# A change to a kernel

A Trainium2 kernel in raw Bass. Each change is traced through the code before it is run; then its result is given, and at the end why.

## The inputs

From the reference program:

~~~python
D_MODEL = 1024
BATCH = 1
SEQ = 1024
DEPTH = 1
N_META = 16
HG_HEADS = 8
HG_DK = 128
HG_DV = D_MODEL // HG_HEADS
HG_KWIDTH = HG_HEADS * HG_DK
HG_VWIDTH = HG_HEADS * HG_DV
CHUNK = 64
SUB = 16
POOL_WINDOWS = (2, 4, 8, 16)
POOL_GROUPS = len(POOL_WINDOWS)
POOL_WIDTH = D_MODEL
POOL_GDIM = POOL_WIDTH // POOL_GROUPS
EPS = 1e-6
IN_SIZES = (HG_KWIDTH, HG_KWIDTH, HG_VWIDTH, HG_VWIDTH, POOL_WIDTH, POOL_WIDTH, D_MODEL, D_MODEL)
IN_COLS = sum(IN_SIZES)
kernel_name = 'hybrid_hgrn2_pool_block'
_drawn_inputs = setup_inputs
def setup_inputs(seed: int = 0) -> dict:
    key = jax.random.key(seed)
    ks = jax.random.split(key, 13)
    nrm = jax.random.normal
    d = D_MODEL
    f32 = jnp.float32
    return {
        'x': nrm(ks[0], (BATCH, SEQ, d), f32),
        'meta_tokens': nrm(ks[1], (N_META, d), f32),
        'norm_w': 1.0 + 0.02 * nrm(ks[2], (DEPTH, d), f32),
        'w_in': nrm(ks[3], (DEPTH, d, IN_COLS), f32) * d ** -0.5,
        'b_in': 0.01 * nrm(ks[4], (DEPTH, IN_COLS), f32),
        'lb_logits': 0.1 * nrm(ks[5], (DEPTH + 1, HG_KWIDTH), f32),
        'hg_norm_w': 1.0 + 0.02 * nrm(ks[6], (DEPTH, HG_VWIDTH), f32),
        'pool_w': nrm(ks[7], (DEPTH, POOL_GROUPS, POOL_GDIM, POOL_GDIM), f32) * POOL_GDIM ** -0.5,
        'pool_scale': 1.0 + 0.02 * nrm(ks[8], (DEPTH, POOL_WIDTH), f32),
        'w_down_hg': nrm(ks[9], (DEPTH, HG_VWIDTH, d), f32) * HG_VWIDTH ** -0.5,
        'w_down_pool': nrm(ks[10], (DEPTH, POOL_WIDTH, d), f32) * POOL_WIDTH ** -0.5,
        'w_out': nrm(ks[11], (DEPTH, d, d), f32) * d ** -0.5,
        'final_norm_w': 1.0 + 0.02 * nrm(ks[12], (d,), f32),
    }
def setup_inputs(seed=0):
    import zlib
    import numpy as np
    out = dict(_drawn_inputs(seed))
    spreads = {}
    factors = {'meta_tokens': 4.583,
     'norm_w': 3.662,
     'b_in': 6.119,
     'hg_norm_w': 8.0,
     'pool_scale': 8.0,
     'final_norm_w': 2.89}
    for name, (base, spread) in spreads.items():
        noise = np.random.default_rng([zlib.crc32(name.encode()), seed]).standard_normal(out[name].shape)
        drawn = base * np.exp(spread * noise) if base else spread * noise
        out[name] = jnp.asarray(drawn.astype(out[name].dtype))
    for name, factor in factors.items():
        out[name] = (out[name] * factor).astype(out[name].dtype)
    return out
~~~

## The kernel

This version passes the check below. Parts that the changes do not touch are left out, as marked.

~~~python
from contextlib import ExitStack
import concourse.bass as bass
from concourse import mybir
ALU = mybir.AluOpType
ACT = mybir.ActivationFunctionType
AX = mybir.AxisListType
F32 = mybir.dt.float32
F32R = mybir.dt.float32r
U8 = mybir.dt.uint8
ds = bass.ds
P = 128
D = 1024
NK = D // P
SEQ = 1024
META = 16
L = META + SEQ
HEADS = 8
CHUNKS = SEQ // P
LEVELS = 7
HALF = 512
WINDOWS = (2, 4, 8, 16)
EPS = 1e-6
Q, F, V, G, U, PG, MH, MP = range(8)
WITH_META = ((0, 348), (348, 346), (694, 346))
# ... lines 25 to 30 stand in the diff
def stream_order():
    order = []
    for j in range(HEADS):
        order += [("in", 8 * F + j), ("in", 8 * V + j), ("in", 8 * Q + j)]
        if j:
# ... lines 36 to 49 left out
def first_unit(j):
    return 0 if isinstance(j, int) and j == 0 else j * 10 - 2
def first_block(j):
    return 0 if isinstance(j, int) and j == 0 else j * 4 - 1
class Steps:
    def __init__(self, eng, sem):
        self.eng, self.sem, self.base, self.n = eng, sem, 0, 0
    def mark(self, instruction):
        instruction.then_inc(self.sem, 1)
        self.n += 1
    def settle(self):
        self.eng.wait_ge(self.sem, self.base + self.n)
    def enter(self, i, i0, per):
        self.start = self.base + self.n
        self.base, self.n = (i - i0) * per + self.start, 0
    def leave(self, per, times):
        assert self.n == per, (self.n, per)
        self.base, self.n = self.start + per * times, 0
def hybrid_block(nc, x, meta, norm_w, wstream, pool_w, b_in, lb_logits, hg_norm_w, pool_scale, final_norm_w, out):
    names = ExitStack()
# ... lines 70 to 76 stand in the diff
            "state_done", "o_mm", "o_squared", "o_mean", "o_rstd", "o_normed", "o_tr", "a_done", "gate_done",
            "smp_stored0", "smp_stored1", "part_made", "part_stored0", "part_stored1",
            "pooled_done", "pgate_done", "pw_loaded", "pw_hi_done", "pw_lo_done", "c_done",
            "spill_loaded0", "spill_loaded1", "merged_done",
            "fnw_loaded", "xr_loaded0", "xr_loaded1", "z_done", "z_squared", "z_mean", "z_rstd",
            "row_done", "row_stored0", "row_stored1", "vec_step", "act_step",
        ]
        S = {n: names.enter_context(nc.semaphore(n)) for n in sem_names}
        here = [16512]
        def at(name, shape, dtype, offset=None):
            size = 4 if dtype != U8 else 1
            for n in shape[1:]:
                size *= n
            if offset is None:
                offset = here[0]
                here[0] += (size + 31) // 32 * 32
            return nc.alloc_sbuf_tensor_at(name, shape, dtype, offset=offset), offset
        h_hi, _ = at("h_hi", [P, NK, L], F32R)
        h_lo, _ = at("h_lo", [P, NK, L], F32R)
        a_hi, a_hi_at = at("a_hi", [P, NK, SEQ], F32R)
        a_lo, a_lo_at = at("a_lo", [P, NK, SEQ], F32R)
        raw, _ = at("raw", [P, 2, D], F32)
        w_hi, _ = at("w_hi", [P, 2, D], F32R)
        w_lo, _ = at("w_lo", [P, 2, D], F32R)
        bias, _ = at("bias", [P, 8, 8], F32)
        cur, _ = at("cur", [P, 3, 8], F32)
        lb, _ = at("lb", [P, HEADS], F32)
        one_minus_lb, _ = at("one_minus_lb", [P, HEADS], F32)
        hgw, _ = at("hgw", [P, HEADS], F32)
        psc, _ = at("psc", [P, NK], F32)
        logits, _ = at("logits", [P, 2, HEADS], F32)
        lexp, _ = at("lexp", [P, 2, HEADS], F32)
        lmax, _ = at("lmax", [P, HEADS], F32)
        x_ss, _ = at("x_ss", [P, 16], F32)
        x_ms, _ = at("x_ms", [P, 16], F32)
        x_rs, _ = at("x_rs", [P, 16], F32)
        o_ss, _ = at("o_ss", [P, CHUNKS], F32)
        o_ms, _ = at("o_ms", [P, CHUNKS], F32)
        o_rs, _ = at("o_rs", [P, CHUNKS], F32)
        minus_half, _ = at("minus_half", [P, 16], F32)
        ones, _ = at("ones", [P, 8], F32)
        ident, _ = at("ident", [P, P], F32)
        top = here[0]
        fg, _ = at("fg", [P, L], F32)
        sn, _ = at("sn", [P, L], F32)
        qr, _ = at("qr", [P, SEQ], F32)
        vt, _ = at("vt", [P, L], F32)
        gt, _ = at("gt", [P, SEQ], F32)
        gs, _ = at("gs", [P, HALF], F32)
        qt, _ = at("qt", [P, SEQ], F32)
        kt, _ = at("kt", [P, L], F32)
        tree, _ = at("tree", [P, L], F32)
        vv, _ = at("vv", [P, SEQ], F32)
        vm, _ = at("vm", [META, P], F32)
# ... lines 131 to 138 stand in the diff
        last = 4 * (NK - 1) * SEQ
        att, _ = at("att", [P, SEQ], F32, a_hi_at + last)
        ek, _ = at("ek", [P, SEQ], F32, a_lo_at + last)
        xin, _ = at("xin", [P, 3, D], F32, a_hi_at)
        nw, _ = at("nw", [P, D], F32, a_hi_at + 12288)
        hrow, _ = at("hrow", [P, 2, D], F32, a_hi_at + 16384)
        xsq, _ = at("xsq", [P, D], F32, a_hi_at + 24576)
        here[0] = top
        sm, _ = at("sm", [P, 2, HALF], F32)
        yb, _ = at("yb", [P, 2, HALF], F32)
        part, _ = at("part", [P, 2, HALF], F32)
        here[0] = top
        uu, _ = at("uu", [P, 2, L], F32)
        pool_a, _ = at("pool_a", [P, L], F32)
        pool_b, _ = at("pool_b", [P, L], F32)
        p_hi, _ = at("p_hi", [P, 2, SEQ], F32R)
        p_lo, _ = at("p_lo", [P, 2, SEQ], F32R)
        pg, _ = at("pg", [P, 2, SEQ], F32)
        pgs, _ = at("pgs", [P, HALF], F32)
        mx, _ = at("mx", [P, 2, HALF], F32)
        pw, _ = at("pw", [P, 512], F32)
        pw_hi, _ = at("pw_hi", [P, 512], F32R)
        pw_lo, _ = at("pw_lo", [P, 512], F32R)
# ... lines 162 to 164 left out
        sp_in, _ = at("sp_in", [P, 2, HALF], F32)
        pt_in, _ = at("pt_in", [P, 2, HALF], F32)
        mg, _ = at("mg", [P, 2, HALF], F32)
        wo0_hi, _ = at("wo0_hi", [P, NK, HALF], F32R)
        wo0_lo, _ = at("wo0_lo", [P, NK, HALF], F32R)
        assert here[0] <= 229368, here[0]
        zz, _ = at("zz", [P, CHUNKS, HALF], F32, a_hi_at + 16384)
        z1, _ = at("z1", [P, 2, HALF], F32, a_lo_at + 16384)
        xr, _ = at("xr", [P, 2, HALF], F32, a_lo_at + 20480)
        ob, _ = at("ob", [P, 2, HALF], F32, a_lo_at + 24576)
        fnw, _ = at("fnw", [P, D], F32, a_lo_at + 28672)
        row, _ = at("row", [P, 2, D], F32, yp_at)
        z_ss, _ = at("z_ss", [P, 2, CHUNKS], F32, yp_at + 8192)
        z_ms, _ = at("z_ms", [P, CHUNKS], F32, yp_at + 8320)
        z_rs, _ = at("z_rs", [P, CHUNKS], F32, yp_at + 8352)
        zsq, _ = at("zsq", [P, HALF], F32, yp_at + 8448)
        wo1_hi = a_hi[:, :, :].rearrange("p k t -> p (k t)")[:, 0:NK * HALF].rearrange("p (k n) -> p k n", k=NK)
        wo1_lo = a_lo[:, :, :].rearrange("p k t -> p (k t)")[:, 0:NK * HALF].rearrange("p (k n) -> p k n", k=NK)
        acc = [names.enter_context(nc.psum_tensor(f"acc{n}", [P, HALF], F32)) for n in range(4)]
        lev = names.enter_context(nc.psum_tensor("lev", [P, HALF], F32))
        misc = [names.enter_context(nc.psum_tensor(f"misc{n}", [P, HALF], F32)) for n in range(2)]
# ... lines 186 to 199 left out
        def level_view(t, m, h):
            return t.rearrange("p (b h j) -> p b h j", h=2, j=1 << m)[:, :, h, :]
# ... lines 202 to 210 left out
        def _(sp):
            sp.dma_start(xin[0:META, 0, :], meta[:, :]).then_inc(x_loaded[0], 16)
# ... lines 213 to 216 left out
            for i in range(3, CHUNKS + 1):
                sp.wait_ge(S["h_row"], i - 2)
# ... lines 219 to 229 left out
        def _(pool):
            steps = Steps(pool, S["pool_step"])
            steps.mark(pool.memset(ident[:, :], 0.0))
            steps.mark(pool.memset(minus_half[:, :], -0.5))
            steps.mark(pool.memset(ones[:, :], 1.0))
# ... lines 235 to 260 stand in the diff
            with pool.Fori(0, HEADS - 1) as r:
                o_rstd(r)
            def store_smp(n, u):
                for h in range(2):
                    pool.wait_ge(S["acc_read"], u + h + 1)
# ... lines 266 to 271 left out
            with pool.Fori(0, NK) as n:
                for h in range(2):
                    pool.wait_ge(S["part_made"], n * 2 + (h + 1))
                    pool.dma_start(part_dram[n, h], part[:, h, :]).then_inc(part_stored[h], 16)
            for h in range(2):
                pool.wait_ge(part_stored[h], 16 * NK)
                pool.wait_ge(smp_stored[h], 16 * NK)
# ... lines 279 to 282 left out
            pool.wait_ge(S["c_done"], 16)
# ... lines 284 to 288 left out
            with pool.Fori(1, NK) as n:
                for h in range(2):
                    pool.wait_ge(S["merged_done"], n * 2 + (h - 1))
                    load_spills(n, h)
            pool.wait_ge(S["acc_done"], U_OUT)
            pool.dma_start(fnw[:, :], final_norm_w[0:1, :].to_broadcast([P, D])).then_inc(S["fnw_loaded"], 16)
# ... lines 295 to 312 left out
        def _(act):
# ... lines 314 to 316 left out
            for dst, src in params:
                act.dma_start(dst, src).then_inc(S["params_loaded"], 16)
            act.dma_start(nw[:, :], norm_w[0:1, :].to_broadcast([P, D])).then_inc(S["norm_row_loaded"], 16)
            def split_hi(b, slot, free, dst=None, left=None):
                if left is not None:
                    act.wait_ge(S["acc_read"], left)
                act.wait_ge(raw_loaded[slot], b * 8 + (16 - 8 * slot))
                after(act, S["acc_done"], free)
                src = raw[:, slot, :] if dst is None else raw[:, slot, :].rearrange("p (k n) -> p k n", k=2)
                act.activation(w_hi[:, slot, :] if dst is None else dst, src, ACT.Copy).then_inc(S["w_hi_ready"], 1)
            def square_x(i):
                rows = tile_of(i)[0]
# ... lines 329 to 331 left out
                act.activation(xsq[0:rows, :], xin[0:rows, i % 3, :], ACT.Square,
                               accum_out=x_ss[0:rows, i:i + 1]).then_inc(S["x_squared"], 1)
            def h_high(i):
                rows, col = tile_of(i)
                act.wait_ge(S["h_tr"], i + 1)
                for q in range(2):
# ... lines 338 to 345 stand in the diff
            h_high(0)
            square_x(2)
            h_high(1)
# ... lines 349 to 356 stand in the diff
                    one = ds(m, 1) if not isinstance(m, int) else slice(m, m + 1)
                    steps.mark(act.activation(cur[:, row:row + 1, :], bias[:, one, :], ACT.Copy, scale=scale))
                copied(0, n, 1.0)
                if negate:
                    copied(1, n, -1.0)
                if before is not None:
                    copied(2, before, 1.0)
                steps.settle()
            def leave(u, bank, dst, n, func, part=None, row=0):
# ... lines 366 to 380 stand in the diff
            def leave_g(r, u, k):
                after(act, S["a_done"], r * 2)
                after(act, S["gate_done"], r * 2 + k)
                leave(u + 8 + k, BANKS10[8 + k], gt[:, k * HALF:(k + 1) * HALF], HALF, ACT.Identity, G, 2)
                act.activation(gs[:, :], acc[BANKS10[8 + k]][:, :], ACT.Sigmoid, bias=cur[:, 2, G:G + 1]) \
                    .then_inc(S["acc_read"], 1)
            def leave_gm(n, u, banks):
                act.wait_ge(S["acc_read"], u)
                biases(n, HEADS - 1)
                for h in range(2):
                    after(act, smp_stored[h], 16 * n)
                    leave(u + h, banks[h], gm[:, h, :], HALF, ACT.Sigmoid, MP) \
                        .then_inc(S["acc_read"], 1)
            def copy_v(r):
# ... lines 395 to 397 left out
                act.activation(vm[:, :], small[0:META, VM], ACT.Copy).then_inc(S["v_copied"], 1)
            def copy_k(r):
                act.wait_ge(S["k_tr"], r + 1)
                for q in range(2):
                    act.activation(ek[:, q * HALF:(q + 1) * HALF], misc[q][:, :], ACT.Copy)
                act.activation(km[:, :], small[0:META, KM], ACT.Copy).then_inc(S["k_copied"], 1)
            def square_o(r):
                act.wait_ge(S["o_mm"], r + 1)
                for q in range(2):
                    ins = act.activation(ek[:, q * HALF:(q + 1) * HALF], misc[q][:, :], ACT.Square)
# ... lines 408 to 420 stand in the diff
                split_hi(b + 1, 0, u, left=u)
# ... lines 422 to 431 stand in the diff
                leave_q(u, 1, BANKS10)
                split_hi(b + 4, 1, u + 8)
                leave_g(r, u, 0)
                square_o(r)
# ... lines 436 to 457 left out
            def mix_body(n, free):
# ... lines 459 to 461 left out
                for h in range(2):
                    after(act, S["part_made"], free + h)
                    leave(u + h, h, sm[:, h, :], HALF, ACT.Sigmoid, MH).then_inc(S["acc_read"], 1)
                split_hi(b + 2, 0, u + 2)
                for h in range(2):
                    leave(u + 2 + h, 2 + h, yb[:, h, :], HALF, ACT.Copy).then_inc(S["acc_read"], 1)
# ... lines 468 to 472 left out
            for h in range(2):
                act.wait_ge(part_stored[h], 16 * NK)
                act.wait_ge(smp_stored[h], 16 * NK)
            def pool_body(g):
# ... lines 477 to 480 left out
                for k in range(3):
                    c0, n = WITH_META[k]
                    leave(u + k, BANKS14[k], uu[:, 0, c0:c0 + n], n, ACT.Identity, U) \
                        .then_inc(S["acc_read"], 1)
                split_hi(b + 2, 0, u + 3)
                for k in range(3):
                    c0, n = WITH_META[k]
                    leave(u + 3 + k, BANKS14[3 + k], uu[:, 1, c0:c0 + n], n, ACT.Identity, U, 2) \
                        .then_inc(S["acc_read"], 1)
                split_hi(b + 3, 1, u + 6)
                act.wait_ge(S["pw_loaded"], g * 16 + 16)
                act.activation(pw_hi[:, :], pw[:, :], ACT.Copy).then_inc(S["pw_hi_done"], 1)
                after(act, S["c_done"], g * 4)
                for k in range(4):
# ... lines 495 to 500 left out
                    act.activation(pgs[:, :], acc[BANKS14[6 + k]][:, :], ACT.Sigmoid, bias=cur[:, row, PG:PG + 1]) \
                        .then_inc(S["acc_read"], 1)
                for k in range(4):
                    after(act, S["c_done"], g * 4 + (k - 1))
                    leave(u + 10 + k, BANKS14[10 + k], mx[:, k % 2, :], HALF, ACT.Copy).then_inc(S["acc_read"], 1)
# ... lines 506 to 510 left out
            act.wait_ge(S["c_done"], 16)
            def down_block(n, bank, split):
                split()
                for h in range(2):
                    after(act, S["merged_done"], n * 2 + (h - 1))
                    leave(n * 2 + (U_DOWN + h), bank + h, yp[:, h, :], HALF, ACT.Copy).then_inc(S["acc_read"], 1)
            down_block(0, 0, lambda: split_hi(BLK_DOWN + 1, 1, U_DOWN))
            down_block(1, 2, lambda: split_hi(BLK_DOWN + 2, 0, U_DOWN + 2))
            with act.Fori(1, NK // 2 - 1) as i:
# ... lines 520 to 530 stand in the diff
                if v:
                    act.wait_ge(S["z_squared"], v)
                src = zz[:, t, :] if n == 0 else z1[:, t % 2, :]
                act.activation(zsq[:, :], src, ACT.Square, accum_out=z_ss[:, n, t:t + 1]).then_inc(S["z_squared"], 1)
            for q in range(4):
                split_hi(BLK_OUT + 4 + q, q % 2, U_OUT, wo1_hi[:, 2 * q:2 * q + 2, :])
            act.wait_ge(S["merged_done"], 2 * NK)
            for v in range(2 * CHUNKS):
                after(act, S["z_done"], v - 1)
                leave(U_OUT + v, v % 4, ob[:, v % 2, :], HALF, ACT.Copy).then_inc(S["acc_read"], 1)
                if v:
                    square_z(v - 1)
            square_z(2 * CHUNKS - 1)
        @block.tensor
        def _(pe):
            def three(out_ap, lhs, rhs, first, final):
                pairs = ((lhs[0], rhs[0]), (lhs[0], rhs[1]), (lhs[1], rhs[0]))
# ... lines 548 to 558 stand in the diff
                if part == 1:
                    ins.then_inc(S["acc_done"], 1)
            def unit(u, bank, slot, rhs, cols):
                for part in range(2):
                    half_unit(u, bank, slot, rhs, cols, part)
            def weights(b):
                pe.wait_ge(S["w_lo_ready"], b + 1)
            def h_transposes(i):
                rows = tile_of(i)[0]
                pe.wait_ge(S["h_row"], i + 1)
                after(pe, S["h_lo_done"], i - 1)
                for k in range(NK):
                    o = (k % 4) * P
                    ins = pe.transpose(h_banks[i % 2][k // 4][:, o:o + rows], hrow[0:rows, i % 2, k * P:(k + 1) * P],
                                       ident[0:rows, 0:rows])
                ins.then_inc(S["h_tr"], 1)
            def v_transposes(r):
                pe.wait_ge(S["acc_read"], first_unit(r) + 6)
# ... lines 577 to 580 left out
                pe.transpose(small[0:META, VM], vt[:, 0:META], ident[:, :]).then_inc(S["v_tr"], 1)
            def diagonal(r):
                pe.wait_ge(S["prepared"], r + 1)
                pe.wait_ge(S["v_copied"], r + 1)
                for c in range(CHUNKS):
                    pe.matmul(small[:, c:c + 1], ek[:, c * P:(c + 1) * P], ones[:, 0:1], start=True, stop=True)
# ... lines 587 to 595 stand in the diff
                pe.wait_ge(S["level_done"], r * LEVELS + LEVELS)
                after(pe, S["a_done"], r * 2)
                for c in range(CHUNKS):
                    pe.transpose(misc[c // 4][:, (c % 4) * P:(c % 4 + 1) * P],
                                 kt[:, META + c * P:META + (c + 1) * P], ident[:, :])
                pe.transpose(small[0:META, KM], kt[:, 0:META], ident[:, :]).then_inc(S["k_tr"], 1)
            def k_times_v(r):
                pe.wait_ge(S["k_copied"], r + 1)
                pe.matmul(small[:, KVM], km[:, :], vm[:, :], start=True, stop=True)
                for c in range(CHUNKS - 1):
                    s = slice(c * P, (c + 1) * P)
                    ins = pe.matmul(misc[c // 4][:, (c % 4) * P:(c % 4 + 1) * P], ek[:, s], vv[:, s],
                                    start=True, stop=True)
                ins.then_inc(S["kv_mm"], 1)
            def outputs(r):
                pe.wait_ge(S["state_done"], r + 1)
                for c in range(CHUNKS):
# ... lines 613 to 615 left out
                    ins = pe.matmul(dst, att[:, s], vv[:, s], start=False, stop=True)
                ins.then_inc(S["o_mm"], 1)
            def o_transposes(r, v_next):
# ... lines 619 to 621 left out
                for c in range(CHUNKS):
                    ins = pe.transpose(misc[c // 4][:, (c % 4) * P:(c % 4 + 1) * P], on[:, c * P:(c + 1) * P],
                                       ident[:, :])
                ins.then_inc(S["o_tr"], 1)
# ... lines 626 to 636 stand in the diff
                elif pos == 16:
                    k_times_v(r)
                elif pos == 18:
                    outputs(r)
# ... lines 641 to 655 stand in the diff
                    for k, c in enumerate(cols):
                        for part in range(2):
                            stage(2 * (u0 + k) + part, j - 1, o_before)
                            if k == 0 and part == 0:
                                weights(b + blk)
# ... lines 661 to 685 left out
            with pe.Fori(0, 4) as g:
# ... lines 687 to 693 left out
                for k in range(4):
                    o, c0 = k // 2, (k % 2) * HALF
                    pe.wait_ge(S["acc_read"], u + (8 + k))
                    for i in range(2):
                        w = slice(i * 256 + o * P, i * 256 + (o + 1) * P)
# ... lines 699 to 718 stand in the diff
        @block.vector
# ... lines 720 to 731 stand in the diff
                dve.tensor_scalar(x_ms[0:rows, i:i + 1], x_ss[0:rows, i:i + 1], 1.0 / D, EPS, ALU.mult, ALU.add) \
                    .then_inc(S["x_mean"], 1)
            def h_row(i):
                rows = tile_of(i)[0]
                dve.wait_ge(S["x_rstd"], i + 1)
                after(dve, S["h_tr"], i - 1)
                dve.scalar_tensor_tensor(hrow[0:rows, i % 2, :], xin[0:rows, i % 3, :], x_rs[0:rows, i:i + 1],
                                         nw[0:rows, :], ALU.mult, ALU.mult).then_inc(S["h_row"], 1)
            def h_low(i):
                rows, col = tile_of(i)
                dve.wait_ge(S["h_hi_done"], i + 1)
                for q in range(2):
                    src = h_banks[i % 2][q][:, :].rearrange("p (k t) -> p k t", k=4)[:, :, 0:rows]
                    ks, ts = slice(4 * q, 4 * q + 4), slice(col, col + rows)
                    ins = dve.tensor_tensor(h_lo[:, ks, ts], src, h_hi[:, ks, ts].bitcast(F32), ALU.subtract)
                ins.then_inc(S["h_lo_done"], 1)
            def split_lo(b, slot, dst=None, hi=None):
                dve.wait_ge(S["w_hi_ready"], b + 1)
                src = raw[:, slot, :]
                if dst is None:
                    dst, hi = w_lo[:, slot, :], w_hi[:, slot, :]
                else:
                    src = src.rearrange("p (k n) -> p k n", k=2)
# ... lines 755 to 772 stand in the diff
            steps.mark(dve.reciprocal(lmax[:, :], lmax[:, :]))
            steps.settle()
# ... lines 775 to 786 stand in the diff
            def diagonal():
                data = small[:, 0:CHUNKS].rearrange("p (c o) -> p c o", o=1).to_broadcast([P, CHUNKS, P])
                keep = dmask[:, :].rearrange("p (o t) -> p o t", o=1).to_broadcast([P, CHUNKS, P])
                steps.mark(dve.copy_predicated(att[:, :].rearrange("p (c t) -> p c t", t=P), keep, data))
            def level(r, m):
                now, x0 = tree_at(m)
                up, _ = tree_at(m + 1)
                pairs = now if m <= 3 else now[:, x0:]
                pairs = pairs.rearrange("p (b h) -> p b h", h=2)
                dve.wait_ge(S["level_mm"], r * LEVELS + m + 1)
                steps.mark(dve.tensor_tensor(up, pairs[:, :, 0], pairs[:, :, 1], ALU.mult))
                j = 1 << m
                if m == 0:
                    diagonal()
                    steps.settle()
                keys = kt[:, :] if m <= 3 else kt[:, META:L]
# ... lines 803 to 811 stand in the diff
                    .then_inc(S["level_done"], 1)
                steps.settle()
            def states(r):
                dve.wait_ge(S["kv_mm"], r + 1)
                decay, _ = tree_at(LEVELS)
                steps.mark(dve.tensor_copy(st[:, 0:P], small[:, KVM]))
                for c in range(CHUNKS - 1):
                    steps.settle()
                    ins = dve.scalar_tensor_tensor(st[:, (c + 1) * P:(c + 2) * P], st[:, c * P:(c + 1) * P],
# ... lines 821 to 824 left out
                ins.then_inc(S["state_done"], 1)
            def normalise_o(r):
# ... lines 827 to 831 left out
                for q in range(2):
                    rs = o_rs[:, 4 * q:4 * q + 4].rearrange("p (c o) -> p c o", o=1).to_broadcast([P, 4, P])
                    ins = dve.tensor_tensor(on[:, q * HALF:(q + 1) * HALF].rearrange("p (c d) -> p c d", d=P),
                                            misc[q][:, :].rearrange("p (c d) -> p c d", d=P), rs, ALU.mult)
                ins.then_inc(S["o_normed"], 1)
            def gate(r, u, k):
                dve.wait_ge(S["acc_read"], u + (9 + k))
# ... lines 839 to 841 left out
            def gated_o(r):
                dve.wait_ge(S["gate_done"], r * 2 + 2)
                dve.wait_ge(S["o_tr"], r + 1)
                for q in range(2):
# ... lines 846 to 850 left out
                    dve.tensor_tensor(a_hi[:, ds(r, 1), s], o, g, ALU.mult)
                    steps.mark(dve.tensor_tensor(pr, o, g, ALU.mult))
                    steps.settle()
                    dve.tensor_tensor(a_lo[:, ds(r, 1), s], pr, a_hi[:, ds(r, 1), s].bitcast(F32), ALU.subtract) \
# ... lines 855 to 860 stand in the diff
                split_lo(b + 1, 0)
                level(r, 0)
                if o_before:
                    gated_o(r - 1)
                level(r, 1)
                level(r, 2)
                split_lo(b + 2, 1)
                level(r, 3)
                level(r, 4)
                level(r, 5)
# ... lines 871 to 876 stand in the diff
                gate(r, u, 1)
            PER_HEAD = 3 + 1 + 2 * LEVELS + (CHUNKS - 1) + 1 + 2
            head_body(1, False)
            with dve.Fori(2, HEADS) as j:
                steps.enter(j, 2, PER_HEAD)
                head_body(j, True)
            steps.leave(PER_HEAD, HEADS - 2)
            r, u, b = HEADS - 1, first_unit(HEADS), first_block(HEADS)
            prepare(r)
            split_lo(b + 1, 0)
# ... lines 887 to 906 left out
            def mix_body(n, stored):
# ... lines 908 to 910 left out
                for h in range(2):
                    dve.wait_ge(S["acc_read"], u + (3 + h))
                    after(dve, part_stored[h], stored)
                    dve.tensor_tensor(part[:, h, :], sm[:, h, :], yb[:, h, :], ALU.mult).then_inc(S["part_made"], 1)
# ... lines 915 to 917 left out
            def pooled(g, k, u):
                w, src = WINDOWS[g], uu[:, k, :]
                dve.wait_ge(S["acc_read"], u + 3 * (k + 1))
# ... lines 921 to 936 left out
            def pool_gate(g, k, u):
                dve.wait_ge(S["acc_read"], u + 7 + k)
# ... lines 939 to 942 left out
            for g in range(4):
# ... lines 944 to 958 left out
                for k in range(4):
                    n, s = 2 * g + k // 2, slice((k % 2) * HALF, (k % 2 + 1) * HALF)
                    dve.wait_ge(S["acc_read"], u + 11 + k)
# ... lines 962 to 967 left out
                    dve.tensor_tensor(a_lo[:, n, s], tmp, a_hi[:, n, s].bitcast(F32), ALU.subtract) \
                        .then_inc(S["c_done"], 1)
            def merge(n, h):
                dve.wait_ge(S["acc_read"], n * 2 + (U_DOWN + h + 1))
                dve.wait_ge(spill_loaded[h], n * 32 + 32)
                s = slice(META + h * HALF, META + (h + 1) * HALF)
                one, hh = ds(n, 1), slice(h, h + 1)
                steps.mark(dve.tensor_tensor(mg[:, hh, :], yp[:, hh, :], sp_in[:, hh, :], ALU.mult))
                steps.settle()
                dve.tensor_tensor(h_hi[:, one, s], mg[:, hh, :], pt_in[:, hh, :], ALU.add)
                steps.mark(dve.tensor_tensor(mg[:, hh, :], mg[:, hh, :], pt_in[:, hh, :], ALU.add))
                steps.settle()
                dve.tensor_tensor(h_lo[:, one, s], mg[:, hh, :], h_hi[:, one, s].bitcast(F32), ALU.subtract) \
                    .then_inc(S["merged_done"], 1)
            PER_PAIR = 8
            with dve.Fori(0, NK // 2 - 1) as i:
                steps.enter(i, 0, PER_PAIR)
                for s in range(2):
                    split_lo(i * 2 + (BLK_DOWN + s + 1), 1 - s)
                    for h in range(2):
# ... lines 988 to 1000 stand in the diff
            def z_of(v):
                n, t = divmod(v, CHUNKS)
                return zz[:, t, :] if n == 0 else z1[:, t % 2, :]
            def add_residual(v):
                dve.wait_ge(S["acc_read"], U_OUT + v + 1)
# ... lines 1006 to 1008 left out
            def finish_rows(t):
# ... lines 1010 to 1017 left out
                for n in range(2):
                    s = slice(n * HALF, (n + 1) * HALF)
                    ins = dve.scalar_tensor_tensor(row[:, t % 2, s], z_of(n * CHUNKS + t), z_rs[:, one], fnw[:, s],
                                                   ALU.mult, ALU.mult)
                ins.then_inc(S["row_done"], 1)
# ... lines 1023 to 1062 left out
~~~

## The check

Each version is built for the chip and then run in the instruction-level simulator with its race detector on. The run must end, and the outputs must be finite and agree with the reference within bounds. A version can fail by a data race, a semaphore race, a deadlock, NaN or inf, wrong values, a read of memory that it has not written, or a refusal by the build. The simulator fills memory that was never written with NaN and refuses most reads of bytes that still belong to an earlier tile.

## Change 1, to the kernel above

~~~diff
--- before.py
+++ after.py
@@ -25,6 +25,7 @@
 NO_META = ((META, HALF), (META + HALF, HALF))
 BLK_TAIL, BLK_MIX, BLK_POOL, BLK_DOWN, BLK_OUT, BLKS = 36, 40, 56, 72, 80, 88
 U_TAIL, U_MIX, U_POOL, U_DOWN, U_OUT, UNITS = 88, 96, 128, 184, 200, 216
+LEVEL_AT = (2, 4, 7, 9, 10, 12, 13)
 BANKS8 = (0, 1, 2, 3, 0, 1, 2, 3)
 BANKS10 = (0, 1, 2, 0, 1, 2, 0, 1, 2, 3)
 BANKS14 = (0, 1, 2, 3, 0, 1, 2, 3, 0, 1, 2, 0, 1, 3)
@@ -70,7 +71,7 @@
     with names:
         sem_names = [
             "params_loaded", "norm_row_loaded", "x_loaded0", "x_loaded1", "x_loaded2", "raw_loaded0", "raw_loaded1",
-            "lb_shifted", "lb_exp", "consts_made", "masks_made", "pool_step",
+            "lb_shifted", "lb_exp", "consts_made", "masks_made", "masks_spread", "pool_step",
             "x_squared", "x_mean", "x_rstd", "h_row", "h_tr", "h_hi_done", "h_lo_done",
             "w_hi_ready", "w_lo_ready", "acc_done", "acc_read",
             "prepared", "v_tr", "v_copied", "level_mm", "level_done", "k_tr", "k_copied", "kv_mm",
@@ -131,8 +132,9 @@
         km, _ = at("km", [META, P], F32)
         st, st_at = at("st", [P, SEQ], F32)
         on, _ = at("on", [P, SEQ], F32, st_at)
-        prod, _ = at("prod", [P, HALF], F32)
-        mask, _ = at("mask", [P, LEVELS, HALF], U8)
+        prod, prod_at = at("prod", [P, HALF], F32)
+        mask1, _ = at("mask1", [P, LEVELS - 1, 64], F32, prod_at)
+        mask, _ = at("mask", [P, LEVELS - 1, HALF], U8)
         dmask, _ = at("dmask", [P, P], U8)
         gm, _ = at("gm", [P, 2, HALF], F32)
         assert here[0] <= 229368, here[0]
@@ -235,26 +237,27 @@
             steps.settle()
             pool.affine_select(out=ident[:, :], in_=ident[:, :], compare_op=ALU.not_equal, fill=1.0, base=0,
                                pattern=[[-1, P]], channel_multiplier=1).then_inc(S["consts_made"], 1)
+            steps.mark(pool.memset(mask1[:, :, :], 1.0))
+            steps.settle()
+            for m in range(LEVELS - 1):
+                w, per = 2 << m, 64 >> m
+                view = mask1[:, m, :].rearrange("p (b j) -> p b j", b=per)
+                steps.mark(pool.affine_select(out=view, in_=view, compare_op=ALU.is_ge, fill=0.0, base=0,
+                                              pattern=[[-w, per], [0, 1 << m]], channel_multiplier=1))
+            steps.settle()
+            for m in range(LEVELS - 1):
+                w, per = 2 << m, 64 >> m
+                view = mask1[:, m, :].rearrange("p (b j) -> p b j", b=per)
+                steps.mark(pool.affine_select(out=view, in_=view, compare_op=ALU.is_ge, fill=0.0, base=(1 << m) - 1,
+                                              pattern=[[w, per], [0, 1 << m]], channel_multiplier=-1))
+            steps.settle()
+            pool.wait_ge(S["consts_made"], 1)
+            pool.tensor_copy(dmask[:, :], ident[:, :]).then_inc(S["masks_made"], 1)
             for i in range(CHUNKS + 1):
                 rows = tile_of(i)[0]
                 pool.wait_ge(S["x_mean"], i + 1)
                 pool.tensor_tensor(x_rs[0:rows, i:i + 1], x_ms[0:rows, i:i + 1], minus_half[0:rows, 0:1],
                                    ALU.pow).then_inc(S["x_rstd"], 1)
-            pool.wait_ge(S["consts_made"], 1)
-            pool.tensor_copy(dmask[:, :], ident[:, :]).then_inc(S["masks_made"], 1)
-            for m in range(LEVELS):
-                w, per = 2 << m, 64 >> m
-                steps.mark(pool.memset(prod[:, :], 1.0))
-                steps.settle()
-                view = prod[:, :].rearrange("p (c b j) -> p c b j", c=CHUNKS, b=per)
-                steps.mark(pool.affine_select(out=view, in_=view, compare_op=ALU.is_ge, fill=0.0, base=0,
-                                              pattern=[[0, CHUNKS], [-w, per], [0, 1 << m]], channel_multiplier=1))
-                steps.settle()
-                steps.mark(pool.affine_select(out=view, in_=view, compare_op=ALU.is_ge, fill=0.0, base=(1 << m) - 1,
-                                              pattern=[[0, CHUNKS], [w, per], [0, 1 << m]], channel_multiplier=-1))
-                steps.settle()
-                pool.tensor_copy(mask[:, m, :], prod[:, :]).then_inc(S["masks_made"], 1)
-                pool.wait_ge(S["masks_made"], m + 2)
             def o_rstd(r):
                 pool.wait_ge(S["o_mean"], r + 1)
                 pool.tensor_tensor(o_rs[:, :], o_ms[:, :], minus_half[:, 0:CHUNKS], ALU.pow).then_inc(S["o_rstd"], 1)
@@ -338,8 +341,6 @@
                     src = h_banks[i % 2][q][:, :].rearrange("p (k t) -> p k t", k=4)[:, :, 0:rows]
                     ins = act.activation(h_hi[:, 4 * q:4 * q + 4, col:col + rows], src, ACT.Copy)
                 ins.then_inc(S["h_hi_done"], 1)
-            act.wait_ge(S["lb_shifted"], 1)
-            act.activation(lexp[:, :, :], lexp[:, :, :], ACT.Exp).then_inc(S["lb_exp"], 1)
             square_x(0)
             split_hi(0, 0, 0)
             square_x(1)
@@ -349,8 +350,8 @@
             split_hi(1, 1, 0)
             for i in range(3, CHUNKS + 1):
                 square_x(i)
-                h_high(i - 1)
-            h_high(CHUNKS)
+                if i < CHUNKS:
+                    h_high(i - 1)
             act.wait_ge(S["params_loaded"], 64)
             def biases(n, before=None, negate=False):
                 def copied(row, m, scale):
@@ -366,15 +367,14 @@
                 act.wait_ge(S["acc_done"], u + 1)
                 b = 0.0 if part is None else cur[:, row, part:part + 1]
                 return act.activation(dst, acc[bank][:, 0:n], func, bias=b)
-            def leave_f(u, k):
+            def leave_f(u, k, bank):
                 c0, n = WITH_META[k]
-                leave(u + k, BANKS10[k], fg[:, c0:c0 + n], n, ACT.Sigmoid, F)
-                act.activation(sn[:, c0:c0 + n], acc[BANKS10[k]][:, 0:n], ACT.Sigmoid, bias=cur[:, 1, F:F + 1],
+                leave(u, bank, fg[:, c0:c0 + n], n, ACT.Sigmoid, F)
+                act.activation(sn[:, c0:c0 + n], acc[bank][:, 0:n], ACT.Sigmoid, bias=cur[:, 1, F:F + 1],
                                scale=-1.0).then_inc(S["acc_read"], 1)
-            def leave_v(u, k, banks):
+            def leave_v(u, k, bank):
                 c0, n = WITH_META[k]
-                leave(u + 3 + k, banks[3 + k], vt[:, c0:c0 + n], n, ACT.Identity, V) \
-                    .then_inc(S["acc_read"], 1)
+                leave(u, bank, vt[:, c0:c0 + n], n, ACT.Identity, V).then_inc(S["acc_read"], 1)
             def leave_q(u, k, banks):
                 leave(u + 6 + k, banks[6 + k], qr[:, k * HALF:(k + 1) * HALF], HALF, ACT.Identity, Q) \
                     .then_inc(S["acc_read"], 1)
@@ -408,13 +408,21 @@
                 ins.then_inc(S["o_squared"], 1)
             biases(0, negate=True)
             for k in range(3):
-                leave_f(0, k)
-            split_hi(2, 0, 3)
-            for k in range(3):
-                leave_v(0, k, BANKS8)
+                leave_f(2 * k, k, BANKS8[2 * k])
+                leave_v(2 * k + 1, k, BANKS8[2 * k + 1])
+                if k == 0:
+                    h_high(CHUNKS - 1)
+                    h_high(CHUNKS)
+                    act.wait_ge(S["lb_shifted"], 1)
+                    act.activation(lexp[:, :, :], lexp[:, :, :], ACT.Exp).then_inc(S["lb_exp"], 1)
+            split_hi(2, 0, 5)
             split_hi(3, 1, 6)
             for k in range(2):
                 leave_q(0, k, BANKS8)
+            act.wait_ge(S["masks_made"], 1)
+            src = mask1[:, :, :].rearrange("p m (o t) -> p m o t", o=1).to_broadcast([P, LEVELS - 1, CHUNKS, 64])
+            act.activation(mask[:, :, :].rearrange("p m (c t) -> p m c t", c=CHUNKS), src, ACT.Copy) \
+                .then_inc(S["masks_spread"], 1)
             def head_body(j):
                 r, u, b = j - 1, first_unit(j), first_block(j)
                 copy_v(r)
@@ -422,10 +430,10 @@
                 biases(j, r, negate=True)
                 act.wait_ge(S["level_done"], r * LEVELS + 1)
                 for k in range(3):
-                    leave_f(u, k)
+                    leave_f(u + k, k, BANKS10[k])
                 split_hi(b + 2, 1, u + 3)
                 for k in range(3):
-                    leave_v(u, k, BANKS10)
+                    leave_v(u + 3 + k, k, BANKS10[3 + k])
                 split_hi(b + 3, 0, u + 6)
                 leave_q(u, 0, BANKS10)
                 copy_k(r)
@@ -520,11 +528,17 @@
                 for s in range(2):
                     down_block(i * 2 + s, 2 * s,
                                lambda: split_hi(i * 2 + (BLK_DOWN + s + 1), 1 - s, i * 4 + (U_DOWN + 2 * s)))
-            down_block(NK - 2, 0, lambda: split_hi(BLK_OUT - 1, 1, U_OUT - 4))
-            def split_out():
-                for q in range(4):
-                    split_hi(BLK_OUT + q, q % 2, 0, wo0_hi[:, 2 * q:2 * q + 2, :])
-            down_block(NK - 1, 2, split_out)
+            def split_out(q):
+                split_hi(BLK_OUT + q, q % 2, 0, wo0_hi[:, 2 * q:2 * q + 2, :])
+            def split_last():
+                split_hi(BLK_OUT - 1, 1, U_OUT - 4)
+                split_out(0)
+                split_out(1)
+            def split_rest():
+                split_out(2)
+                split_out(3)
+            down_block(NK - 2, 0, split_last)
+            down_block(NK - 1, 2, split_rest)
             def square_z(v):
                 n, t = divmod(v, CHUNKS)
                 act.wait_ge(S["z_done"], v + 1)
@@ -548,11 +562,13 @@
                 for n, (a, b) in enumerate(pairs):
                     ins = pe.matmul(out_ap, a, b, start=first and n == 0, stop=final and n == 2)
                 return ins
-            def half_unit(u, bank, slot, rhs, cols, part):
+            def half_unit(u, bank, slot, rhs, cols, part, late=None):
                 c0, n = cols
                 if part == 0:
                     after(pe, S["acc_read"], u - 2)
                 for k in range(4 * part, 4 * part + 4):
+                    if late is not None and k == late[0]:
+                        pe.wait_ge(late[1], late[2])
                     w = slice(k * P, (k + 1) * P)
                     ins = three(acc[bank][:, 0:n], (w_hi[:, slot, w], w_lo[:, slot, w]),
                                 (rhs[0][:, k, c0:c0 + n], rhs[1][:, k, c0:c0 + n]), k == 0, k == NK - 1)
@@ -587,9 +603,10 @@
             def level(r, m):
                 if m:
                     pe.wait_ge(S["level_done"], r * LEVELS + m)
+                rows = P if m < LEVELS - 1 else P // 2
                 for c in range(CHUNKS):
                     q = level_view(qt[:, c * P:(c + 1) * P], m, 1)
-                    ins = pe.matmul(lev[:, c * 64:(c + 1) * 64], kt[:, META + c * P:META + (c + 1) * P], q,
+                    ins = pe.matmul(lev[0:rows, c * 64:(c + 1) * 64], kt[:, META + c * P:META + c * P + rows], q,
                                     start=True, stop=True)
                 ins.then_inc(S["level_mm"], 1)
             def k_transposes(r):
@@ -626,11 +643,11 @@
             def stage(pos, r, o_before):
                 if pos == 0:
                     v_transposes(r)
-                elif pos in (1, 3, 5, 7, 9, 11, 13):
-                    if pos == 1:
+                elif pos in LEVEL_AT:
+                    if pos == LEVEL_AT[0]:
                         diagonal(r)
-                    level(r, pos // 2)
-                elif pos == 2 and o_before:
+                    level(r, LEVEL_AT.index(pos))
+                elif pos == 3 and o_before:
                     o_transposes(r - 1, True)
                 elif pos == 15:
                     k_transposes(r)
@@ -641,15 +658,17 @@
             hs, aa = (h_hi, h_lo), (a_hi, a_lo)
             head_blocks = ((0, WITH_META), (3, WITH_META), (6, NO_META), (8, NO_META))
             pe.wait_ge(S["consts_made"], 1)
-            for blk, (u0, cols) in enumerate(head_blocks[:3]):
-                for k, c in enumerate(cols):
-                    if blk == 0:
-                        for i in ((0, 1, 2, 3), (4, 5, 6), (7, 8))[k]:
-                            h_transposes(i)
-                        pe.wait_ge(S["h_lo_done"], (4, 7, 9)[k])
+            for k, cols in enumerate(WITH_META):
+                for i in ((0, 1, 2, 3), (4, 5, 6), (7, 8))[k]:
+                    h_transposes(i)
+                pe.wait_ge(S["h_lo_done"], (4, 7, 9)[k])
+                for blk in range(2):
                     if k == 0:
                         weights(blk)
-                    unit(u0 + k, BANKS8[u0 + k], blk % 2, hs, c)
+                    unit(2 * k + blk, BANKS8[2 * k + blk], blk, hs, cols)
+            weights(2)
+            for k, cols in enumerate(NO_META):
+                unit(6 + k, BANKS8[6 + k], 0, hs, cols)
             def head_body(j, o_before):
                 u, b = first_unit(j), first_block(j)
                 for blk, (u0, cols) in enumerate(head_blocks):
@@ -699,20 +718,25 @@
                         ins = three(acc[BANKS14[10 + k]][:, :], (pw_hi[:, w], pw_lo[:, w]),
                                     (p_hi[:, i, c0:c0 + HALF], p_lo[:, i, c0:c0 + HALF]), i == 0, i == 1)
                     ins.then_inc(S["acc_done"], 1)
-            pe.wait_ge(S["c_done"], 16)
+            pe.wait_ge(S["c_done"], 12)
             with pe.Fori(0, NK // 2) as i:
                 for s in range(2):
                     weights(i * 2 + (BLK_DOWN + s))
                     for h in range(2):
-                        unit(i * 4 + (U_DOWN + 2 * s + h), 2 * s + h, s, aa, (h * HALF, HALF))
-            pe.wait_ge(S["merged_done"], 2 * NK)
+                        for part in range(2):
+                            half_unit(i * 4 + (U_DOWN + 2 * s + h), 2 * s + h, s, aa, (h * HALF, HALF), part,
+                                      (6, S["c_done"], 16))
+            pe.wait_ge(S["merged_done"], 2 * NK - 2)
             for n, wo in enumerate(((wo0_hi, wo0_lo), (wo1_hi, wo1_lo))):
-                weights(BLK_OUT + 4 * n + 3)
                 for t in range(CHUNKS):
                     v = n * CHUNKS + t
                     pe.wait_ge(S["acc_read"], U_OUT + v - 2)
                     s = slice(META + t * P, META + (t + 1) * P)
                     for k in range(NK):
+                        if t == 0 and k % 2 == 0:
+                            weights(BLK_OUT + 4 * n + k // 2)
+                        if v in (0, 4) and k == NK - 1:
+                            pe.wait_ge(S["merged_done"], 2 * NK - 1 + v // 4)
                         ins = three(acc[v % 4][:, :], (h_hi[:, k, s], h_lo[:, k, s]), (wo[0][:, k, :], wo[1][:, k, :]),
                                     k == 0, k == NK - 1)
                     ins.then_inc(S["acc_done"], 1)
@@ -720,12 +744,6 @@
         def _(dve):
             steps = Steps(dve, S["vec_step"])
             steps.mark(dve.memset(att[:, :], 0.0))
-            dve.wait_ge(S["params_loaded"], 64)
-            steps.mark(dve.tensor_tensor(lmax[:, :], logits[:, 0, :], logits[:, 1, :], ALU.max))
-            steps.settle()
-            for n in range(2):
-                ins = dve.tensor_tensor(lexp[:, n, :], logits[:, n, :], lmax[:, :], ALU.subtract)
-            ins.then_inc(S["lb_shifted"], 1)
             def x_mean(i):
                 rows = tile_of(i)[0]
                 dve.wait_ge(S["x_squared"], i + 1)
@@ -755,18 +773,23 @@
                 dve.tensor_tensor(dst, src, hi.bitcast(F32), ALU.subtract).then_inc(S["w_lo_ready"], 1)
             x_mean(0)
             dve.wait_ge(S["norm_row_loaded"], 16)
-            h_row(0)
-            x_mean(1)
-            h_row(1)
-            split_lo(0, 0)
-            h_low(0)
-            for i in range(2, CHUNKS + 1):
-                x_mean(i)
+            for i in range(CHUNKS + 1):
                 h_row(i)
-                h_low(i - 1)
+                if i < CHUNKS:
+                    x_mean(i + 1)
+                if i == 1:
+                    split_lo(0, 0)
+                if i:
+                    h_low(i - 1)
                 if i == 3:
                     split_lo(1, 1)
             h_low(CHUNKS)
+            dve.wait_ge(S["params_loaded"], 64)
+            steps.mark(dve.tensor_tensor(lmax[:, :], logits[:, 0, :], logits[:, 1, :], ALU.max))
+            steps.settle()
+            for n in range(2):
+                ins = dve.tensor_tensor(lexp[:, n, :], logits[:, n, :], lmax[:, :], ALU.subtract)
+            ins.then_inc(S["lb_shifted"], 1)
             dve.wait_ge(S["lb_exp"], 1)
             steps.mark(dve.tensor_tensor(lmax[:, :], lexp[:, 0, :], lexp[:, 1, :], ALU.add))
             steps.settle()
@@ -775,12 +798,15 @@
             steps.mark(dve.tensor_tensor(lb[:, :], lexp[:, 0, :], lmax[:, :], ALU.mult))
             steps.settle()
             steps.mark(dve.tensor_scalar(one_minus_lb[:, :], lb[:, :], -1.0, 1.0, ALU.mult, ALU.add))
-            dve.wait_ge(S["masks_made"], LEVELS + 1)
-            def prepare(r):
-                dve.wait_ge(S["acc_read"], first_unit(r) + 8)
+            dve.wait_ge(S["masks_spread"], 1)
+            def prepare_gates(r, u):
+                dve.wait_ge(S["acc_read"], u)
+                dve.wait_ge(S["masks_spread"], 1)
                 one = ds(r, 1)
                 steps.mark(dve.tensor_scalar(kt[:, :], sn[:, :], one_minus_lb[:, one], None, ALU.mult))
                 steps.mark(dve.tensor_scalar(fg[:, :], fg[:, :], one_minus_lb[:, one], lb[:, one], ALU.mult, ALU.add))
+            def prepare(r):
+                dve.wait_ge(S["acc_read"], first_unit(r) + 8)
                 steps.settle()
                 steps.mark(dve.tensor_tensor(ek[:, :], qr[:, :], kt[:, META:L], ALU.mult))
                 dve.tensor_tensor(qt[:, :], qr[:, :], fg[:, META:L], ALU.mult).then_inc(S["prepared"], 1)
@@ -803,9 +829,12 @@
                 nb = (L if m <= 3 else SEQ) >> (m + 1)
                 ks = level_view(keys, m, 0)
                 dve.tensor_tensor(ks, ks, pairs[:, :, 1:2].to_broadcast([P, nb, j]), ALU.mult)
-                steps.mark(dve.copy_predicated(level_view(att[:, :], m, 1),
-                                               mask[:, m, :].rearrange("p (b j) -> p b j", j=j),
-                                               lev[:, :].rearrange("p (b j) -> p b j", j=j)))
+                a, p = level_view(att[:, :], m, 1), lev[:, :].rearrange("p (b j) -> p b j", j=j)
+                if m < LEVELS - 1:
+                    keep = mask[:, m, :].rearrange("p (b j) -> p b j", j=j)
+                    steps.mark(dve.copy_predicated(a, keep, p))
+                else:
+                    steps.mark(dve.tensor_copy(a[0:P // 2], p[0:P // 2]))
                 queries = now[:, x0:].rearrange("p (b h) -> p b h", h=2)
                 qs = level_view(qt[:, :], m, 1)
                 dve.tensor_tensor(qs, qs, queries[:, :, 0:1].to_broadcast([P, SEQ >> (m + 1), j]), ALU.mult) \
@@ -855,6 +884,7 @@
                         .then_inc(S["a_done"], 1)
             split_lo(2, 0)
             split_lo(3, 1)
+            prepare_gates(0, 6)
             def head_body(j, o_before):
                 r, u, b = j - 1, first_unit(j), first_block(j)
                 prepare(r)
@@ -871,6 +901,7 @@
                 split_lo(b + 3, 0)
                 level(r, 6)
                 states(r)
+                prepare_gates(j, u + 3)
                 split_lo(b + 4, 1)
                 gate(r, u, 0)
                 normalise_o(r)
@@ -988,13 +1019,12 @@
                         merge(i * 2 + s, h)
             steps.leave(PER_PAIR, NK // 2 - 1)
             split_lo(BLK_OUT - 1, 1)
-            for h in range(2):
-                merge(NK - 2, h)
-            for q in range(4):
-                ks = slice(2 * q, 2 * q + 2)
-                split_lo(BLK_OUT + q, q % 2, wo0_lo[:, ks, :], wo0_hi[:, ks, :])
-            for h in range(2):
-                merge(NK - 1, h)
+            for n in range(NK - 2, NK):
+                for q in range(2 * (n - NK + 2), 2 * (n - NK + 3)):
+                    ks = slice(2 * q, 2 * q + 2)
+                    split_lo(BLK_OUT + q, q % 2, wo0_lo[:, ks, :], wo0_hi[:, ks, :])
+                for h in range(2):
+                    merge(n, h)
             for q in range(4):
                 ks = slice(2 * q, 2 * q + 2)
                 split_lo(BLK_OUT + 4 + q, q % 2, wo1_lo[:, ks, :], wo1_hi[:, ks, :])
~~~

### Trace

1. Hunks in the diff's order.
- Constants: `LEVEL_AT` added. Semaphore `masks_spread` added.
- SBUF: `mask1` [P,6,64] F32 laid on `prod`; `mask` shrinks to six levels.
- Pool: `mask1` built by two `affine_select` loops; one `masks_made` increment, placed before the `x_rstd` loop.
- ACT: the lexp Exp moves behind the first `leave_f`/`leave_v`; `h_high(7)` and `h_high(8)` move there too; prelude units interleave F and V; a spread copy writes `mask` and increments `masks_spread` after `leave_q`; the output-weight splits are regrouped.
- PE: `half_unit` gains `late`; level 6 uses 64 rows; stages move; the prelude is reordered; waits on `c_done` and `merged_done` loosen.
- DVE: the lb work moves later; h order changes; the wait on `masks_made` becomes one on `masks_spread`; `prepare_gates` is split out; level 6 uses `tensor_copy`; the tail order changes.

2. Space and aliasing. `mask1` takes 6·64·4 = 1536 bytes, inside the 2048 of `prod`. `mask` drops from 3584 to 3072 bytes, so the region shrinks.

3. Pool masks. Is each select ordered after the write it reads? The memset is settled before the first loop, the first loop before the second, and the second before `pool.tensor_copy(dmask[:, :], ident[:, :]).then_inc(S["masks_made"], 1)`. So `masks_made` = 1 implies that `mask1` is complete. None of these waits depends on another engine, so the Pool reaches the increment. For m = 0 the view is 64 blocks of 1; for m = 5 it is 2 blocks of 32; both fill 64 columns.

4. Prelude through the h tiles: can it stall? DVE at i = 1 does `h_row(1)` and `x_mean(2)`; the latter needs ACT's `square_x(2)`, which sits behind `h_high(0)`, which needs only `h_row(0)`. In the middle, i = 4: `x_mean(5)` needs `square_x(5)`, behind `h_high(3)`, which needs `h_tr` 4; PE's `h_transposes(3)` needs `h_row` 4 and `h_lo_done` 2, both already issued. At i = 7, `x_mean(8)` needs `square_x(8)` behind `h_high(6)`; `h_transposes(6)` needs `h_row` 7 and `h_lo_done` 5, and both are met.

5. The last tiles. `h_high(7)` now stands after `leave_f(0, 0, ...)` and `leave_v(1, 0, ...)`. Those need `acc_done` 1 and 2, from units 0 and 1, which need `h_lo_done` 4 and `w_lo_ready` 2; `split_lo(0, 0)` and `split_lo(1, 1)` supply the latter by i = 3. PE then does tiles 4 to 6, waits `h_lo_done` 7, runs units 2 and 3 (`acc_read` 1 for unit 3), and transposes 7 and 8. ACT's `h_high(7)` and `h_high(8)` follow, DVE finishes `h_low(8)`, and `lb_shifted` and `lb_exp` are exchanged. No stall here. The `h_banks` definition is left out, so its bank overlap with acc cannot be settled.

6. Units 4 and 5 need `acc_read` 2 and 3 and `h_lo_done` 9. ACT reaches `leave_f(2, ...)`, `leave_v(3, ...)`, then 4 and 5. After them `acc_done` = 6, `acc_read` = 6 and `w_lo_ready` = 2, because only blocks 0 and 1 have had `split_lo`.

7. Next on ACT: `split_hi(2, 0, 5)` needs `acc_done` 5, which is right because block 0's last unit is now 4. `split_hi(3, 1, 6)` needs 6, block 1's last unit being 5. Both can pass once the raw loads arrive; the SP lines for those loads are left out. Then `leave_q(0, k, BANKS8)` calls `leave(6, ...)`, whose line is `act.wait_ge(S["acc_done"], u + 1)`, that is `acc_done` ≥ 7. Only after both `leave_q` calls does ACT issue the copy into `mask` with `.then_inc(S["masks_spread"], 1)`.

8. Who raises `acc_done` to 7? PE, in unit 6, after `weights(2)`, which is `pe.wait_ge(S["w_lo_ready"], b + 1)` = 3. The third `w_lo_ready` increment comes from DVE's `split_lo(2, 0)`.

9. Where does DVE stand? After `one_minus_lb` it issues, at block level and not inside a function, `dve.wait_ge(S["masks_spread"], 1)`. The call `split_lo(2, 0)` is written after it, past a run of function definitions that issue nothing when defined. Is there an earlier `split_lo` of block 2? The printed i loop calls it only at i == 1 and i == 3. So DVE waits for `masks_spread` before it can do block 2's low half.

10. The circle: DVE waits for `masks_spread`; ACT gives that after `acc_done` 7; PE gives that after `w_lo_ready` 3; DVE gives that after its wait. Could an engine run past its own wait? Each engine has one instruction stream with its own program counter, and semaphores are the only link between them, as the Trainium skill's architecture overview says; a wait holds what follows in that stream. Could Pool or SP raise any of the three? In the printed code `masks_spread` has a single incrementer, the ACT spread copy; `acc_done` comes from PE; `w_lo_ready` comes from `split_lo`. The old wait was on `masks_made`, which Pool met alone, so the old position closed no circle. The second wait inside `prepare_gates`, after `split_lo(2, 0)` and `split_lo(3, 1)`, would not close it, but the first one does.

11. Remaining places, briefly. Level 6 writes `lev[0:64]` and reads `p[0:P // 2]`, so rows 64 and up stay unread. At m = 6 the old mask kept exactly rows 0 to 63 (p − 63 ≤ 0), so the copy is equivalent. `LEVEL_AT` has seven positions, and 15, 16 and 18 stay free for `k_transposes`, `k_times_v` and `outputs`.

12. Tail. PE's entry wait on `c_done` falls to 12, and k = 6 waits for 16 before rows 6 and 7 of `a_hi` are read; the writes go n = 2g + k//2, so 12 covers rows 0 to 5. For the output, `merged_done` 14 covers rows 0 to 6 and k = 7 waits 15 at v = 0 and 16 at v = 4, matching tokens 0–511 and 512–1023. Weights are waited per pair at t = 0. None of these is reached.

13. Weighing. The circle of steps 7 to 10 rests on printed program order and fixed counts, so every schedule meets it in the prelude, before any head is processed. No race or value fault was established ahead of it. The forecast is that DVE, ACT and PE stop waiting on one another and the run does not end.

Verdict before the run: it deadlocks (chance of passing: 3 in 100).

### Result

The version deadlocked.

~~~text
DeadlockException: Deadlock detected!
simulate(): machine quiescent with 12 timeline(s) still parked — deadlock:
  Core 0: DVE waits for ACT, ACT waits for PE, PE waits for DVE.
  The program has branches, so an instruction said to be still to come may never run.
  Core 0: DVE is stuck at I-4130 (EventSemaphore, just before kernel.py:773): masks_spread (Sem111) is 0 and must be >= 1. ACT I-499 (Activation, kernel.py:424) would add 1, but comes 2 instructions after I-495, where ACT is stuck.
  Core 0: ACT is stuck at I-495 (Activation, kernel.py:369): acc_done (Sem122) is 6 and must be >= 7. PE I-1595 (Matmult, kernel.py:563) would add 1, but comes 24 instructions after I-1571, where PE is stuck; 77 more instructions would add to it.
  Core 0: PE is stuck at I-1571 (EventSemaphore, just before kernel.py:563): w_lo_ready (Se
~~~

## Trying a fix

Step 10's circle: DVE waits at `masks_spread` 0, ACT in `leave(6, ...)` at `acc_done` 6, needing 7; PE's `w_lo_ready` entry is cut off. The block-level wait before `split_lo(2, 0)` must go; the wait inside `prepare_gates` still guards the masks.

~~~diff
--- before.py
+++ after.py
@@ -799,5 +799,4 @@
             steps.settle()
             steps.mark(dve.tensor_scalar(one_minus_lb[:, :], lb[:, :], -1.0, 1.0, ALU.mult, ALU.add))
-            dve.wait_ge(S["masks_spread"], 1)
             def prepare_gates(r, u):
                 dve.wait_ge(S["acc_read"], u)
~~~

DVE now reaches `split_lo(2, 0)`, so `w_lo_ready` gets to 3, units 6 and 7 run, and ACT issues the spread copy. The wait kept in `prepare_gates` precedes every use of `mask`, `dmask` and `prod`, and orders `one_minus_lb` through the third `w_lo_ready` increment. No step count changes. The risk is a second fault in the regrouped head stages or tail, which the first run never reached; their printed counts close. Chance of passing: 86 in 100.

The patched version passed the check.

The pass confirms that the wait which closed the circle was the fault, and that the one kept in `prepare_gates` closes none; the patched version was not run on a chip. The patch cures the fault and gives up no part of the change. The forecast's "precedes every use of `mask`, `dmask` and `prod`" holds at most for DVE: Pool and ACT fill the masks earlier, and that `prod` is used later rests on left-out lines.

## Why change 1 failed

A wait may stand in a stream only if nothing that its increment depends on comes later in that same stream. This comes from the code's program order; the Trainium skill's architecture overview supports it, since engines have separate instruction streams and meet only through semaphores. Before the change the masks came from Pool, and what Pool needed from DVE had been issued ahead of DVE's wait. A chip would hang too, since the three waits cannot be satisfied; not run.

The trace in hindsight. The forecast of the trace was right; steps 7 to 10 decided it.

One aside in step 10 is false: "The old wait was on `masks_made`, which Pool met alone". In the earlier kernel Pool's mask code stood after `pool.wait_ge(S["x_mean"], i + 1)` for nine tiles, and DVE supplies `x_mean`. DVE issues those before its own wait, so the conclusion of no circle holds.

Step 5 left the `h_banks` overlap open for unprinted lines, and step 7 the raw loads. The failing run settles that the loads did not stop ACT before `leave_q`. It says nothing of steps 11 and 12, which lie beyond the stop; the patched version ran through those places and passed.

To carry over. When a change moves the producer of a semaphore to another engine's stream, list what that engine must wait for before the increment, and what those waits need in turn from other engines, and check that no such item stands behind the consumer's wait in the consumer's own stream.
